# A change to a kernel

A Trainium2 kernel in Tile for eight cores. Each change is traced through the code before it is run; then its result is given, and at the end why.

## The inputs

From the reference program:

~~~python
D_MODEL = 1024
BATCH = 1
SEQ = 1024
DEPTH = 2
HEAD_DIM = 64
DIFF_HEADS = D_MODEL // (4 * HEAD_DIM)
FOX_HEADS = D_MODEL // (2 * HEAD_DIM)
DIFF_QK = DIFF_HEADS * 2 * HEAD_DIM
DIFF_V = DIFF_HEADS * 2 * HEAD_DIM
FOX_QK = FOX_HEADS * HEAD_DIM
FOX_V = FOX_HEADS * HEAD_DIM
ATTN_IN_SPLIT = (DIFF_QK, DIFF_QK, DIFF_V, FOX_QK, FOX_QK, FOX_V, FOX_HEADS)
ATTN_IN_WIDTH = sum(ATTN_IN_SPLIT)
ATTN_OUT_WIDTH = DIFF_V + FOX_V
Q_BLOCK = 128
FORGET_BIAS_INIT = 3.0
RNN_BLOCK_W = 128
RNN_WIDTH = (4 * D_MODEL // 3) // RNN_BLOCK_W * RNN_BLOCK_W
RNN_BLOCKS = RNN_WIDTH // RNN_BLOCK_W
CONV_WIDTH = 4
RG_C = 8.0
D_FF = 4 * D_MODEL
PLE_DIM = 256
N_ATTN_LAYERS = (DEPTH + 1) // 2
N_REC_LAYERS = DEPTH // 2
NORM_EPS = 1e-6
SUBLN_EPS = 1e-5
kernel_name = "hybrid_diff_fox_rglru_block"
~~~

## The kernel

This version passes the check below.

~~~python
import math
import numpy as np
import ml_dtypes
from concourse import mybir
import concourse.bass as bass
from concourse.libnrt import PhysicalAddress, get_dma_mask_from_physical, logical_to_physical_core_id
from concourse.kernels.custom_comms.operand import DstId, remote_transfer
BF = mybir.dt.bfloat16
F32 = mybir.dt.float32
ACT = mybir.ActivationFunctionType
ALU = mybir.AluOpType
AX = mybir.AxisListType
ET = mybir.EngineType
G8 = [list(range(8))]
NEG = -1.0e30
LAM0 = 0.8 - 0.6 * math.exp(0.0)
RING = 16
NENG = 8
def input_shard_spec():
    tok = ("core_a", "core_b", "hbm")
    return {"x": (None, tok, None), "p": (None, None, tok, None)}
def _phys(logical, node_id_4):
    return logical_to_physical_core_id(logical, node_id_4, trn_type="TRN2")
def _to_rank0(arm):
    rank = arm.logical % 8
    dst = _phys(arm.logical - rank, arm.node_id_4)
    free = get_dma_mask_from_physical(int(arm) % 128, dst)
    engines = [e for e in range(16) if free >> e & 1][:NENG]
    assert len(engines) == NENG, (arm, free)
    return rank, PhysicalAddress.from_phys(dst), sum(1 << e for e in engines)
def _tables():
    bf = ml_dtypes.bfloat16
    qi = np.arange(128)
    eye = np.eye(128, dtype=np.float32)
    maskN = np.where(qi[None, :] > qi[:, None], NEG, 0.0)
    cb = np.concatenate([eye, maskN, np.ones((128, 128))], axis=1).astype(bf)
    tri = (qi[:, None] <= qi[None, :]).astype(np.float32)
    cf = np.concatenate([tri, np.ones((128, 128)), eye], axis=1).astype(np.float32)
    pc = np.zeros((8, 128, 20), np.float32)
    aug = np.zeros((8, 12, 1024), np.float32)
    tpos = np.arange(1024)
    for r in range(8):
        pc[r, :, 0:8] = (np.arange(8) < r)[None, :]
        if r > 0:
            pc[r, :, 8 + r - 1] = 1.0
        pc[r, :, 16] = 1.0 if r == 0 else 0.0
        pc[r, :, 17] = 0.0 if r == 0 else 1.0
        sl = 2.0 ** (-8.0 * (r // 2 + 1) / 4)
        aug[r, 0:3] = 1.0
        aug[r, 3] = -sl * 128 * (tpos // 128)
        aug[r, 4] = -sl * (tpos % 128)
        aug[r, 6] = sl * 128 * (tpos // 128)
        aug[r, 7] = sl * (tpos % 128)
        aug[r, 9:12] = 1.0
    sel = np.zeros((10, 10, 128), np.float32)
    for n in range(10):
        sel[n, n] = 1.0
    return cb, cf, pc, aug.astype(bf), sel.reshape(10, 1280).astype(bf)
def kernel(tc, ins, outs):
    nc = tc.nc
    PS = bass.MemoryType.PSUM
    cb_np, cf_np, pc_np, aug_np, sel_np = _tables()
    t_cb = nc.inline_tensor(cb_np, name="cb_tab")
    t_cf = nc.inline_tensor(cf_np, name="cf_tab")
    t_pc = nc.inline_tensor(pc_np, name="pc_tab")
    t_aug = nc.inline_tensor(aug_np, name="aug_tab")
    t_sel = nc.inline_tensor(sel_np, name="sel_tab")
    pid = nc.sync.partition_id()
    with (
        tc.tile_pool(name="cst", bufs=1) as cst,
        tc.tile_pool(name="wst", bufs=RING) as wst,
        tc.tile_pool(name="psa", bufs=4, space=PS) as psa,
        tc.manual_schedule(engines={ET.PE, ET.Activation, ET.DVE, ET.Pool, ET.SP}),
    ):
        _body(tc, nc, ins, outs, cst, wst, psa, pid, t_cb, t_cf, t_pc, t_aug, t_sel)
def _body(tc, nc, ins, outs, cst, wst, psa, pid, t_cb, t_cf, t_pc, t_aug, t_sel):
    V_, S_, P_, T_ = nc.vector, nc.scalar, nc.gpsimd, nc.tensor
    dma = nc.sync.dma_start
    cnt = [0]
    def nm(s):
        cnt[0] += 1
        return f"{s}_{cnt[0]}"
    def pa(shape=(128, 512), dt=F32):
        return psa.tile(list(shape), dt, name=nm("pa"), tag="pa")
    def pb(dt=F32):
        return psb.tile([128, 1024], dt, name=nm("pb"), tag="pb")
    YS = [slice(0, 512), slice(512, 768), slice(768, 1024)]
    def ytiles():
        return [psf.tile([128, 512], F32, name=nm("y"), tag="y")[:, 0:sl.stop - sl.start] for sl in YS]
    def wtile(dt=BF):
        return wst.tile([128, 4096 if dt == BF else 2048], dt, name=nm("w"), tag="w")
    def load_rows(src, r0, nk):
        t = wtile()
        v = t[:, 0:nk * 1024].rearrange("p (k n) -> p k n", n=1024)
        s = src[r0:r0 + nk * 128, :].rearrange("(k p) n -> p k n", p=128)
        for k in range(nk):
            dma(out=v[:, k], in_=s[:, k])
        return v
    def load_cols(src, c0, n, then=None):
        t = wtile()
        v = t[:, 0:8 * n].rearrange("p (k n) -> p k n", n=n)
        s = src[:, c0:c0 + n].rearrange("(k p) n -> p k n", p=128)
        for k in range(0, 8, 2):
            dma(out=v[:, k:k + 2], in_=s[:, k:k + 2])
            if k == 2 and then is not None:
                then()
        return v
    def exchange(i, out, in_, **pat):
        inc = cc.remote_dma_broadcast_einops(out, in_, remote_sem=cc.sems[i], **pat)
        cc.wait_inc(cc.sems[i], inc, acquire=[out])
    gscr = cst.tile([128, 8], BF, name="gscr")
    gscr32 = cst.tile([128, 1], F32, name="gscr32")
    def gate_loads(i, src):
        dma(out=gscr[:, i:i + 1] if src.dtype == BF else gscr32[:], in_=src)
    def filler(n, rhs):
        ps = pa()
        for _ in range(n):
            T_.matmul(ps[:], ident, rhs, start=True, stop=True)
    sA = tc.tile_pool(name="sA", bufs=1)
    sa = sA.__enter__()
    evD = sa.tile([128, 8, 128], BF, name="evD")
    evF = sa.tile([128, 8, 64], BF, name="evF")
    evH = cst.tile([128, 8, 30], BF, name="evH")
    evC = cst.tile([128, 8, 20], F32, name="evC")
    xgt = [wtile(), wtile()]
    xg = [xgt[j // 2][:, (j % 2) * 2048:(j % 2 + 1) * 2048].rearrange("p (r f) -> p r f", r=8) for j in range(4)]
    ccm = tc.collective(replica_groups=G8, shared_outs=xg + [evD[:], evF[:], evH[:], evC[:]], sems=8)
    cc = ccm.__enter__()
    wqk = sa.tile([128, 8, 256], BF, name="wqk")
    wv = sa.tile([128, 8, 193], BF, name="wv")
    def wcols(c0):
        return ins["attn_w_in"][0, :, c0].rearrange("(k p) n -> p k n", p=128)
    xo = cst.tile([128, 1024], BF, name="xo")
    cb = cst.tile([128, 384], BF, name="cb")
    ident, mN, onesb = cb[:, 0:128], cb[:, 128:256], cb[:, 256:384]
    prow0 = sa.tile([8, 128], BF, name="prow0")
    dma(out=xo[:], in_=ins["x"][0, :, :])
    dma(out=cb[:], in_=t_cb[:, :])
    dma(out=prow0[:], in_=ins["ln_mix_pre"][0, :].rearrange("(k p) -> k p", p=128))
    dma(out=wqk[:, :, 0:64], in_=wcols(bass.ds(pid * 64, 64)))
    dma(out=wqk[:, :, 64:128], in_=wcols(bass.ds(pid * 64 + 1536, 64)))
    dma(out=wqk[:, :, 128:192], in_=wcols(bass.ds(pid * 64 + 512, 64)))
    dma(out=wqk[:, :, 192:256], in_=wcols(bass.ds(pid * 64 + 2048, 64)))
    qTd = sa.tile([70, 1024], BF, name="qTd")
    kTd = sa.tile([70, 1024], BF, name="kTd")
    qTf = sa.tile([70, 1024], BF, name="qTf")
    kTf = sa.tile([70, 1024], BF, name="kTf")
    dma(out=qTd[64:70, :], in_=t_aug[bass.ds(pid, 1), 0:6, :].rearrange("o r t -> (o r) t"))
    dma(out=kTd[64:70, :], in_=t_aug[bass.ds(pid, 1), 6:12, :].rearrange("o r t -> (o r) t"))
    gbc = cst.tile([128, 6, 1024], BF, name="gbc")
    for i, (n, l) in enumerate([("ple_norm", 0), ("ple_norm", 1), ("ln_mix_post", 0), ("ln_mlp_post", 0), ("ln_mix_post", 1), ("ln_mlp_post", 1)]):
        dma(out=gbc[0:1, i, :], in_=ins[n][l:l + 1, :])
    mineX = [sa.tile([128, 256], BF, name=f"mineX{j}") for j in range(4)]
    S_.preload_act_table_set("natural_log_exp_and_others")
    eps6 = cst.tile([128, 1], F32, name="eps6")
    V_.memset(eps6[:], 1e-6)
    tiny = cst.tile([128, 1], F32, name="tiny")
    V_.memset(tiny[:], 1e-30)
    mhalf = cst.tile([128, 8], F32, name="mhalf")
    V_.memset(mhalf[:], -0.5)
    zeros8 = cst.tile([128, 8], F32, name="zeros8")
    V_.memset(zeros8[:], 0.0)
    kc = sa.tile([128, 8, 70], BF, name="kc")
    qc = sa.tile([128, 8, 70], BF, name="qc")
    P_.memset(kc[:], 0.0)
    P_.memset(qc[:], 0.0)
    P_.memset(kc[:, :, 67:70], 1.0)
    P_.memset(qc[:, :, 64:67], 1.0)
    junk = sa.tile([128, 1024], BF, name="junk", tag="jk")
    ss = sa.tile([128, 2], F32, name="ss")
    rs = sa.tile([128, 1], F32, name="rs")
    V = sa.tile([128, 8, 193], BF, name="V")
    z18 = sa.tile([128, 18], F32, name="z18")
    g0 = sa.tile([128, 8], F32, name="g0")
    S_.activation(junk[:, 0:512], xo[:, 0:512], ACT.Square, scale=1.0 / 32, accum_out=ss[:, 0:1])
    V_.scalar_tensor_tensor(junk[:, 512:1024], xo[:, 512:1024], 1.0 / 1024, xo[:, 512:1024], op0=ALU.mult, op1=ALU.mult, accum_out=ss[:, 1:2])
    V_.scalar_tensor_tensor(rs[:], ss[:, 0:1], 1e-6, ss[:, 1:2], op0=ALU.add, op1=ALU.add)
    P_.tensor_tensor(rs[:], rs[:], mhalf[:, 0:1], ALU.pow)
    pp0 = pa((128, 8), BF)
    T_.transpose(pp0[:], prow0[:], cb[0:8, 0:8])
    V_.tensor_copy(g0[:], pp0[:])
    filler(4, xo[:, 0:512])
    rsh = sa.tile([128, 1], BF, name="rsh")
    rsl = sa.tile([128, 1], F32, name="rsl")
    dgh = sa.tile([128, 128], BF, name="dgh")
    dgl = sa.tile([128, 128], BF, name="dgl")
    V_.tensor_copy(rsh[:], rs[:])
    V_.tensor_scalar(dgh[:], ident, rs[:], None, op0=ALU.mult)
    V_.tensor_tensor(rsl[:], rs[:], rsh[:], ALU.subtract)
    V_.tensor_scalar(dgl[:], ident, rsl[:], None, op0=ALU.mult)
    for j in range(4):
        hp = pa((128, 256))
        for i in range(2):
            k = 2 * j + i
            T_.matmul(hp[:, i * 128:(i + 1) * 128], xo[:, k * 128:(k + 1) * 128], dgh[:], start=(i == 0), stop=False)
            T_.matmul(hp[:, i * 128:(i + 1) * 128], xo[:, k * 128:(k + 1) * 128], dgl[:], start=False, stop=(i == 1))
        for i in range(2):
            k = 2 * j + i
            if j % 2 == 0:
                V_.tensor_scalar(mineX[j][:, i * 128:(i + 1) * 128], hp[:, i * 128:(i + 1) * 128], g0[:, k:k + 1], None, op0=ALU.mult)
            else:
                S_.mul(mineX[j][:, i * 128:(i + 1) * 128], hp[:, i * 128:(i + 1) * 128], g0[:, k:k + 1])
        exchange(j, xg[j], mineX[j][:], repeat="R p f -> S p R f")
    filler(4, xo[:, 0:512])
    for i in range(6):
        P_.partition_broadcast(gbc[:, i, :], gbc[0:1, i, :])
    P_.tensor_scalar(ss[:], ss[:], 1.0, 0.0, op0=ALU.mult, op1=ALU.add)
    gate_loads(0, mineX[3][:, 0:1])
    dma(out=wv[:, :, 64:65], in_=wcols(bass.ds(pid + 3072, 1)))
    dma(out=wv[:, :, 0:64], in_=wcols(bass.ds(pid * 64 + 2560, 64)))
    dma(out=wv[:, :, 65:193], in_=wcols(bass.ds((pid // 2) * 128 + 1024, 128)))
    prow = sa.tile([128, 128], BF, name="prow")
    V_.memset(prow[:], 0.0)
    dma(out=prow[0:8, :], in_=ins["ln_mix_pre"][1, :].rearrange("(k p) -> k p", p=128))
    dma(out=prow[16:32, :], in_=ins["ln_mlp_pre"][:, :].rearrange("l (k p) -> (l k) p", p=128))
    dma(out=prow[32:72, :], in_=ins["rec_conv_w"][0, :, :].rearrange("t (k p) -> (t k) p", p=128))
    dma(out=prow[72:82, :], in_=ins["rec_a_param"][0:1, :].rearrange("o (k p) -> (o k) p", p=128))
    dma(out=prow[82:83, :], in_=ins["diff_subln"][0:1, :])
    dma(out=prow[83:93, :], in_=ins["rec_conv_b"][0:1, :].rearrange("o (k p) -> (o k) p", p=128))
    bfg = sa.tile([128, 1], BF, name="bfg")
    dma(out=bfg[:], in_=ins["attn_b_forget"][0:1, bass.ds(pid, 1)].to_broadcast([128, 1]))
    cf = cst.tile([128, 384], F32, name="cf")
    dma(out=cf[:], in_=t_cf[:, :])
    tri32, ones32, id32 = cf[:, 0:128], cf[:, 128:256], cf[:, 256:384]
    lqk = cst.tile([128, 4, 64], BF, name="lqk")
    for i, n in enumerate(["diff_lambda_q1", "diff_lambda_k1", "diff_lambda_q2", "diff_lambda_k2"]):
        dma(out=lqk[:, i, :], in_=ins[n][0:1, :].to_broadcast([128, 64]))
    wout = [load_rows(ins["attn_w_out"][0], 0, 4), load_rows(ins["attn_w_out"][0], 512, 4)]
    wproj = wtile()[:].rearrange("p (l k n) -> p l k n", l=2, k=2)
    for l in range(2):
        dma(out=wproj[:, l], in_=ins["ple_w_proj"][l, :, :].rearrange("(k p) n -> p k n", p=128))
    pl = cst.tile([128, 2, 256], BF, name="pl")
    dma(out=pl[:], in_=ins["p"][:, 0, :, :].rearrange("l t c -> t l c"))
    pcm = cst.tile([128, 20], F32, name="pcm")
    dma(out=pcm[:], in_=t_pc[bass.ds(pid, 1), :, :].rearrange("o p f -> (o p) f"))
    bias3 = cst.tile([128, 2, 128], BF, name="bias3")
    P_.memset(bias3[:], 0.0)
    for i, n in enumerate(["rec_bx", "rec_ba"]):
        dma(out=bias3[0:10, i, :], in_=ins[n][0, :].rearrange("(n p) -> n p", p=128))
    sel = cst.tile([128, 10, 128], BF, name="sel")
    P_.memset(sel[:], 0.0)
    dma(out=sel[0:10, :, :], in_=t_sel[:, :].rearrange("r (n t) -> r n t", n=10))
    qks = {}
    for qk in range(2):
        for half in range(2):
            qks[qk, half] = pa()
    for j in range(4):
        for qk in range(2):
            for i in range(2):
                for half in range(2):
                    T_.matmul(qks[qk, half][:].rearrange("p (r t) -> p r t", r=4), wqk[:, 2 * j + i, qk * 128:(qk + 1) * 128],
                              xg[j][:, half * 4:half * 4 + 4, i * 128:(i + 1) * 128], start=(j == 0 and i == 0), stop=(j == 3 and i == 1))
    def evac(eng, dst, qk, half, lo):
        o, i = dst[0:64, half * 512:half * 512 + 512], qks[qk, half][lo:lo + 64, :]
        if eng is S_:
            S_.mul(o, i, 0.125 if qk == 0 else 1.0)
        else:
            V_.tensor_scalar(o, i, 0.125 if qk == 0 else 1.0, None, op0=ALU.mult)
    sP = tc.tile_pool(name="sP", bufs=3)
    sp = sP.__enter__()
    psB = tc.tile_pool(name="psb", bufs=2, space=bass.MemoryType.PSUM)
    psb = psB.__enter__()
    zp = pb()
    def z_mm(j):
        for i in range(2):
            for tb in range(8):
                T_.matmul(zp[:, tb:tb + 1], xg[j][:, tb, i * 128:(i + 1) * 128], wv[:, 2 * j + i, 64:65],
                          start=(j == 0 and i == 0 and tb == 0), stop=(j == 3 and i == 1 and tb == 7))
    evac(V_, qTd, 0, 1, 0)
    evac(S_, qTd, 0, 0, 0)
    evac(V_, kTd, 1, 0, 0)
    evac(S_, kTd, 1, 1, 0)
    evac(V_, qTf, 0, 0, 64)
    evac(S_, kTf, 1, 0, 64)
    evac(V_, qTf, 0, 1, 64)
    evac(S_, kTf, 1, 1, 64)
    z_mm(0)
    z_mm(1)
    def v_x(tb):
        ps = pa()
        for k in range(8):
            T_.matmul(ps[:, 0:193], xg[k // 2][:, tb, (k % 2) * 128:(k % 2 + 1) * 128], wv[:, k, :], start=(k == 0), stop=(k == 7))
        S_.copy(V[:, tb, :], ps[:, 0:193])
        P_.memset(V[:, tb, 64:65], 1.0)
    pcol = cst.tile([128, 128], F32, name="pcol")
    g_mix1 = pcol[:, 0:8]
    g_mlp = [pcol[:, 16:24], pcol[:, 24:32]]
    bf32 = sa.tile([128, 1], F32, name="bf32")
    e18 = sa.tile([128, 18], F32, name="e18")
    def pcol_prep():
        pp = pa((128, 128), BF)
        T_.transpose(pp[:], prow[:], ident)
        V_.tensor_copy(pcol[:], pp[:])
        V_.tensor_copy(bf32[:], bfg[:])
    def fox_prep0():
        V_.tensor_scalar(z18[:, 0:8], zp[:, 0:8], bf32[:], None, op0=ALU.add)
        V_.tensor_copy(z18[:, 8:18], pcol[:, 72:82])
    def fox_ln():
        S_.activation(e18[:], z18[:], ACT.Abs)
        S_.activation(e18[:], e18[:], ACT.Exp, scale=-1.0)
        S_.activation(e18[:], e18[:], ACT.Ln, bias=1.0)
    lf = sa.tile([128, 18], F32, name="lf")
    ex = sa.tile([128, 8], F32, name="ex")
    cc32 = sa.tile([128, 8], F32, name="cc32")
    ls4 = cst.tile([128, 10], F32, name="ls4")
    def fox_prep1():
        V_.scalar_tensor_tensor(lf[:], z18[:], 0.0, e18[:], op0=ALU.min, op1=ALU.subtract)
        V_.tensor_scalar(ls4[:], lf[:, 8:18], 4.0, None, op0=ALU.mult)
        V_.memset(ex[:, 0:1], 0.0)
        V_.tensor_tensor_scan(ex[:, 1:8], lf[:, 0:7], zeros8[:, 0:7], 0.0, op0=ALU.add, op1=ALU.add)
        cps = pa((128, 8), F32)
        T_.matmul(cps[:], tri32, lf[:, 0:8], start=True, stop=False)
        T_.matmul(cps[:], ones32, ex[:], start=False, stop=True)
        return cps
    def fox_prep2(cps):
        V_.tensor_copy(cc32[:], cps[:])
        for i in range(3):
            P_.tensor_copy(qc[:, :, 67 + i], cc32[:])
            P_.tensor_scalar(kc[:, :, 64 + i], qc[:, :, 67 + i], -1.0, None, op0=ALU.mult)
            if i < 2:
                P_.tensor_tensor(cc32[:], cc32[:], qc[:, :, 67 + i], ALU.subtract)
    def fox_prep3(cols, dst, copy):
        rp = pa((128, 1024), BF)
        for b in range(8):
            T_.transpose(rp[0:70, b * 128:(b + 1) * 128], cols[:, b, :], ident)
        copy(dst[64:70, :], rp[64:70, :])
    mineD = sa.tile([128, 8, 128], BF, name="mineD")
    mineF = sa.tile([128, 8, 64], BF, name="mineF")
    db = sa.tile([128, 4, 128], BF, name="db")
    oT = sa.tile([128, 8, 128], BF, name="oT")
    blocks = [(0, i) for i in (7, 6, 0, 5, 1, 4, 2, 3)] + [(1, i) for i in range(7, -1, -1)]
    st = {}
    def a_nat(b):
        m, i = blocks[b]
        qT, kT = ((qTd, kTd), (qTf, kTf))[m]
        w = (i + 1) * 128
        q = qT[0:70, i * 128:(i + 1) * 128]
        sn = pb()
        for c in range(0, w, 512):
            e = min(c + 512, w)
            T_.matmul(sn[:, c:e], q, kT[0:70, c:e], start=True, stop=(e != w))
        T_.matmul(sn[:, w - 128:w], ident, mN, start=False, stop=True)
        nmx = sp.tile([128, 1], F32, name=nm("nmx"), tag="nmx")
        V_.tensor_reduce(nmx[:], sn[:, 0:w], axis=AX.X, op=ALU.max, negate=True)
        pN = sp.tile([128, 1024], BF, name=nm("pN"), tag="pN")
        S_.activation(pN[:, 0:w], sn[:, 0:w], ACT.Exp, bias=nmx[:])
        st[b] = (w, pN)
    def a_tr(b):
        w, pN = st[b]
        tT = pa((128, 1024), BF)
        for c in range(0, w, 128):
            T_.transpose(tT[:, c:c + 128], pN[:, c:c + 128], ident)
        pT = sp.tile([128, 1024], BF, name=nm("pT"), tag="pT", bufs=3)
        V_.tensor_copy(pT[:, 0:w], tT[:, 0:w])
        st[b] = (w, pT)
    def a_pv(b):
        m, i = blocks[b]
        w, pT = st.pop(b)
        c0, vw, sc, oc, mine = ((64, 129, 0, 1, mineD), (0, 65, 64, 0, mineF))[m]
        o = pa((128, 256), F32)
        for j in range(i + 1):
            T_.matmul(o[:, 0:vw], pT[:, j * 128:(j + 1) * 128], V[:, j, c0:c0 + vw], start=(j == 0), stop=(j == i))
        rc = sp.tile([128, 1], F32, name=nm("rc"), tag="rc")
        V_.reciprocal(rc[:], o[:, sc:sc + 1])
        S_.mul(mine[:, i, :], o[:, oc:oc + vw - 1], rc[:])
    nlam = cst.tile([128, 1], F32, name="nlam")
    sg8 = cst.tile([128, 1], F32, name="sg8")
    lt = sa.tile([128, 2, 64], F32, name="lt")
    lsum = sa.tile([128, 2], F32, name="lsum")
    def lam_prep(part):
        if part == 0:
            P_.tensor_tensor(lt[:], lqk[:, 0:4:2, :], lqk[:, 1:4:2, :], ALU.mult)
            P_.tensor_scalar(sg8[:], pcol[:, 82:83], 1.0 - LAM0, 0.0, op0=ALU.mult, op1=ALU.add)
        elif part == 1:
            V_.tensor_reduce(lsum[:], lt[:], axis=AX.X, op=ALU.add)
            S_.activation(lsum[:], lsum[:], ACT.Exp)
        else:
            V_.scalar_tensor_tensor(nlam[:], lsum[:, 1:2], -LAM0, lsum[:, 0:1], op0=ALU.add, op1=ALU.subtract)
    d32 = sa.tile([128, 4, 128], F32, name="d32")
    dsq = sa.tile([128, 4, 128], F32, name="dsq")
    dss = sa.tile([128, 4], F32, name="dss")
    def combine1():
        evv = evD[:].rearrange("p (h m) f -> p h m f", m=2)
        P_.tensor_scalar(d32[:], evv[:, :, 1, :], nlam[:], 0.0, op0=ALU.mult, op1=ALU.add)
        P_.tensor_tensor(d32[:], d32[:], evv[:, :, 0, :], ALU.add)
        P_.tensor_tensor(dsq[:], d32[:], d32[:], ALU.mult)
    def combine2():
        V_.tensor_reduce(dss[:], dsq[:], axis=AX.X, op=ALU.add)
        V_.tensor_scalar(dss[:], dss[:], 1.0 / 128, 1e-5, op0=ALU.mult, op1=ALU.add)
        P_.tensor_tensor(dss[:], dss[:], mhalf[:, 0:4], ALU.pow)
    def combine3():
        V_.tensor_tensor(db[:], d32[:], dss[:].unsqueeze(2).to_broadcast([128, 4, 128]), ALU.mult)
    cps = None
    pre0 = {}
    def load_mlp(l, c):
        return load_cols(ins["mlp_w_up"][l], c * 512, 512), load_rows(ins["mlp_w_down"][l], c * 512, 4)
    pre0[0] = load_mlp(0, 0)
    pre0[1] = load_mlp(0, 1)
    for s in range(19):
        if s == 0:
            pcol_prep()
        if s < 16:
            a_nat(s)
        if s == 0:
            z_mm(2)
            z_mm(3)
            fox_prep0()
        for tb in range(3 * s, min(3 * s + 3, 8)):
            v_x(tb)
        if s == 1:
            fox_ln()
        if s == 2:
            cps = fox_prep1()
        if s == 3:
            fox_prep2(cps)
        if s == 5:
            fox_prep3(kc, kTf, V_.tensor_copy)
        if s == 6:
            fox_prep3(qc, qTf, S_.copy)
        if 2 <= s <= 17:
            a_tr(s - 2)
        if s >= 3:
            a_pv(s - 3)
        if s in (4, 8, 9):
            lam_prep((4, 8, 9).index(s))
        if s == 10:
            exchange(4, evD[:], mineD[:], rearrange="R P S F -> S P R F")
            gate_loads(1, evD[:, 7, 0:1])
            combine1()
    def f_exchange():
        exchange(5, evF[:], mineF[:], rearrange="R P S F -> S P R F")
        gate_loads(2, evF[:, 7, 0:1])
    wu2 = load_cols(ins["mlp_w_up"][0], 1024, 512, then=f_exchange)
    pre0[2] = (wu2, load_rows(ins["mlp_w_down"][0], 1024, 4))
    psB.__exit__(None, None, None)
    psF = tc.tile_pool(name="psf", bufs=4, space=bass.MemoryType.PSUM)
    psf = psF.__enter__()
    ehs = {}
    def ple_a(l, pool):
        tp = pa((128, 256), BF)
        for k in range(2):
            T_.transpose(tp[:, k * 128:(k + 1) * 128], pl[:, l, k * 128:(k + 1) * 128], ident)
        pT2 = pool.tile([128, 256], BF, name=nm("plT"))
        V_.tensor_copy(pT2[:], tp[:])
        return pT2
    def ple_b(l, pool, pT2):
        ej = pool.tile([128, 1024], BF, name=nm("ej"), tag="jk")
        es = pool.tile([128, 2], F32, name=nm("es"))
        eps = [pa(), pa()]
        for hf in range(2):
            sl = slice(hf * 512, (hf + 1) * 512)
            for k in range(2):
                T_.matmul(eps[hf][:], pT2[:, k * 128:(k + 1) * 128], wproj[:, l, k, sl], start=(k == 0), stop=(k == 1))
            S_.activation(ej[:, sl], eps[hf][:], ACT.Square, scale=1.0 / 32, accum_out=es[:, hf:hf + 1])
        return eps, es
    def ple_c(l, eps, es):
        er = cst.tile([128, 1024], BF, name=nm("er"))
        r1 = cst.tile([128, 1], F32, name=nm("er1"))
        for hf in range(2):
            sl = slice(hf * 512, (hf + 1) * 512)
            V_.tensor_tensor(er[:, sl], eps[hf][:], gbc[:, l, sl], ALU.mult)
        V_.scalar_tensor_tensor(r1[:], es[:, 0:1], eps6[:], es[:, 1:2], op0=ALU.add, op1=ALU.add)
        P_.tensor_tensor(r1[:], r1[:], mhalf[:, 0:1], ALU.pow)
        ehs[l] = (er, r1)
    def ple_scale(l):
        er, r1 = ehs[l]
        V_.tensor_scalar(er[:], er[:], r1[:], 0.5, op0=ALU.mult, op1=ALU.mult)
    combine2()
    pT0 = ple_a(0, sa)
    combine3()
    filler(3, wout[0][:, 0, 0:512])
    tpf = pa((128, 512), BF)
    for k in range(4):
        T_.transpose(tpf[:, k * 128:(k + 1) * 128], evF[:, 2 * k:2 * k + 2, :].rearrange("p a b -> p (a b)"), ident)
    S_.copy(oT[:, 4:8, :], tpf[:].rearrange("p (k t) -> p k t", k=4))
    ep0 = ple_b(0, sa, pT0)
    m = ytiles()
    def out_half(hf, first):
        for y, sl in zip(m, YS):
            for k in range(4):
                T_.matmul(y, oT[:, 4 * hf + k, :], wout[hf][:, k, sl], start=(first and k == 0), stop=(not first and k == 3))
    out_half(1, True)
    tpd = pa((128, 512), BF)
    for k in range(4):
        T_.transpose(tpd[:, k * 128:(k + 1) * 128], db[:, k, :], ident)
    V_.tensor_scalar(oT[:, 0:4, :], tpd[:].rearrange("p (k t) -> p k t", k=4), sg8[:], None, op0=ALU.mult)
    out_half(0, False)
    ple_c(0, *ep0)
    sP.__exit__(None, None, None)
    sA.__exit__(None, None, None)
    sB = tc.tile_pool(name="sB", bufs=1)
    sb = sB.__enter__()
    class H:
        pass
    def evac_T(hT, tp, q, gain):
        dst = hT[:, 2 * q:2 * q + 2, :]
        src = tp[:].rearrange("p (k t) -> p k t", k=2)
        if gain is None:
            if q % 2 == 0:
                V_.tensor_copy(dst, src)
            else:
                S_.copy(dst, src)
        elif q % 2 == 0:
            V_.tensor_tensor(dst, src, gain[:, 2 * q:2 * q + 2].unsqueeze(2).to_broadcast([128, 2, 128]), ALU.mult)
        else:
            for k in range(2):
                S_.mul(hT[:, 2 * q + k, :], tp[:, k * 128:(k + 1) * 128], gain[:, 2 * q + k:2 * q + k + 1])
    def tr_q(hb, q):
        tp = pa((128, 256), BF)
        for k in range(2):
            kk = 2 * q + k
            T_.transpose(tp[:, k * 128:(k + 1) * 128], hb[:, kk * 128:(kk + 1) * 128], ident)
        return tp
    def post_norm(y, g, h, hb, epst, gain, warm=0, keep=True):
        hp = [pa(), pa()]
        for k in range(8):
            T_.matmul(hp[k // 4][:, (k % 4) * 128:(k % 4 + 1) * 128], hb[:, k * 128:(k + 1) * 128], ident, start=(k % 4 == 0), stop=False)
        s3 = sb.tile([128, 3], F32, name=nm("s3"))
        r = sb.tile([128, 2], F32, name=nm("r"))
        jk = sb.tile([128, 1024], BF, name=nm("jk"), tag="jk")
        yg = sb.tile([128, 1024], BF, name=nm("yg"), tag="yg", bufs=2)
        def sq(i):
            S_.activation(jk[:, YS[i]], y[i], ACT.Square, scale=1.0 / 32, accum_out=s3[:, i:i + 1])
        def ym(i):
            V_.tensor_tensor(yg[:, YS[i]], y[i], g[:, YS[i]], ALU.mult)
        sq(0)
        ym(1)
        sq(1)
        ym(0)
        sq(2)
        V_.scalar_tensor_tensor(r[:, 0:1], s3[:, 0:1], epst, s3[:, 1:2], op0=ALU.add, op1=ALU.add)
        V_.tensor_tensor(r[:, 1:2], r[:, 0:1], s3[:, 2:3], ALU.add)
        P_.tensor_tensor(r[:, 1:2], r[:, 1:2], mhalf[:, 0:1], ALU.pow)
        ym(2)
        dr = sb.tile([128, 128], BF, name=nm("dr"), tag="dr", bufs=2)
        V_.tensor_scalar(dr[:], ident, r[:, 1:2], None, op0=ALU.mult)
        if warm:
            filler(warm, hb[:, 0:512])
        hT = sb.tile([128, 8, 128], BF, name=nm("hT"), tag="hT", bufs=2)
        for k in range(8):
            T_.matmul(hp[k // 4][:, (k % 4) * 128:(k % 4 + 1) * 128], yg[:, k * 128:(k + 1) * 128], dr[:], start=False, stop=(k % 4 == 3))
        for i in range(2):
            src = hp[0][:, i * 256:(i + 1) * 256].rearrange("p (k t) -> p k t", k=2)
            if gain is None:
                V_.tensor_copy(hT[:, 2 * i:2 * i + 2, :], src)
            else:
                V_.tensor_tensor(hT[:, 2 * i:2 * i + 2, :], src, gain[:, 2 * i:2 * i + 2].unsqueeze(2).to_broadcast([128, 2, 128]), ALU.mult)
        if gain is None:
            for i in range(2):
                S_.copy(hT[:, 4 + 2 * i:6 + 2 * i, :], hp[1][:, i * 256:(i + 1) * 256].rearrange("p (k t) -> p k t", k=2))
        else:
            for k in range(4):
                S_.mul(hT[:, 4 + k, :], hp[1][:, k * 128:(k + 1) * 128], gain[:, 4 + k:5 + k])
        hn = sb.tile([128, 1024], F32, name=nm("h"), tag="h", bufs=2)
        V_.scalar_tensor_tensor(hn[:], yg[:], r[:, 1:2], h[:], op0=ALU.mult, op1=ALU.add)
        if not keep:
            return None, hT, hn
        hbn = sb.tile([128, 1024], BF, name=nm("hb"), tag="hb", bufs=2)
        S_.copy(hbn[:], hn[:])
        return hbn, hT, hn
    def meansq(hb):
        v = sb.tile([128, 1], F32, name=nm("v"))
        jk = sb.tile([128, 1024], BF, name=nm("jk"), tag="jk")
        S_.activation(jk[:], hb[:], ACT.Square, scale=1.0 / 32, accum_out=v[:])
        V_.tensor_scalar(v[:], v[:], 1e-6, None, op0=ALU.add)
        return v
    def mlp(hb, hT, l, side, pre):
        f = ytiles()
        epsv = sb.tile([128, 1], F32, name=nm("epsv"))
        acts = {}
        def down(c, i):
            a, wd = acts[c]
            for j in range(4):
                T_.matmul(f[i], a[:, j * 128:(j + 1) * 128], wd[:, j, YS[i]], start=(c == 0 and j == 0), stop=(c == 7 and j == 3))
        for c in range(8):
            wu, wd = pre[c] if c in pre else load_mlp(l, c)
            a = sb.tile([128, 512], BF, name=nm("a"), tag="act", bufs=3)
            u = pa()
            for i in range(32):
                j, k = (i % 4, i // 4) if c == 0 else (i // 8, i % 8)
                T_.matmul(u[:, j * 128:(j + 1) * 128], wu[:, k, j * 128:(j + 1) * 128], hT[:, k, :], start=(i == 0), stop=(i == 31))
            r = sb.tile([128, 512], F32, name=nm("r"), tag="relu", bufs=2)
            S_.activation(r[:], u[:], ACT.Relu)
            V_.scalar_tensor_tensor(a[:], u[:], 0.0, r[:], op0=ALU.max, op1=ALU.mult)
            acts[c] = (a, wd)
            if c == 1:
                v = meansq(hb)
                V_.scalar_tensor_tensor(epsv[:], v[:], 1e-6, v[:], op0=ALU.mult, op1=ALU.mult)
            if 1 <= c <= 6:
                for i in range(3):
                    down(c - 1, i)
            side(c)
        for i in range(3):
            down(6, i)
            down(7, i)
        return f, epsv
    def ple(hT, he, l, cols, done, last=False):
        wg = [load_rows(ins["ple_w_gate"][l], 0, 4), load_rows(ins["ple_w_gate"][l], 512, 4)]
        t = sb.tile([128, 1280], F32, name=nm("t"), tag="he")[:, 0:1024]
        ob = sb.tile([128, 1024], BF, name=nm("hb"), tag="hb", bufs=2)
        hn = sb.tile([128, 1024], F32, name=nm("h"), tag="h", bufs=2)
        for q, sl in enumerate(cols):
            z = pa((128, sl.stop - sl.start), F32)
            for k in range(8):
                T_.matmul(z[:], hT[:, k, :], wg[k // 4][:, k % 4, sl], start=(k == 0), stop=(k == 7))
            S_.activation(t[:, sl], z[:], ACT.Tanh, scale=0.5)
            V_.tensor_tensor(t[:, sl], t[:, sl], ehs[l][0][:, sl], ALU.mult)
            V_.tensor_tensor(ob[:, sl], t[:, sl], he[:, sl], ALU.add)
            done(q, sl, ob)
        if last:
            return ob, None
        V_.tensor_tensor(hn[:], t[:], he[:], ALU.add)
        return ob, hn
    h1b, h1T, h1 = post_norm(m, gbc[:, 2, :], xo, xo, eps6[:], g_mlp[0], warm=5)
    diagw = wtile()[:].rearrange("p (i t) -> p i t", t=128)
    diagw2 = sb.tile([128, 8, 128], BF, name="diagw2")
    def dgw(i):
        return diagw[:, i, :] if i < 32 else diagw2[:, i - 32, :]
    warm = sb.tile([128, 1], F32, name="warm")
    W3 = sb.tile([128, 10, 3, 3], F32, name="W3")
    P_.memset(W3[:], 0.0)
    for i in range(3):
        for j in range(i, 3):
            P_.tensor_copy(W3[:, :, i, j], pcol[:, 32 + (j - i) * 10:42 + (j - i) * 10])
    p1 = {}
    def side0(c):
        if c == 0:
            ple_scale(0)
        if c == 6:
            S_.activation(warm[:], eps6[:], ACT.Tanh)
        if c == 3:
            p1["a"] = ple_a(1, sb)
        if c == 4:
            p1["b"] = ple_b(1, sb, p1["a"])
            ple_c(1, *p1["b"])
        if c == 5:
            ple_scale(1)
        for i in range(c * 5, c * 5 + 5):
            V_.tensor_scalar(dgw(i), ident, pcol[:, 32 + i:33 + i], None, op0=ALU.mult)
    def add_e(h, l):
        he = sb.tile([128, 1280], F32, name=nm("he"), tag="he", bufs=1)[:, 0:1024]
        V_.tensor_tensor(he[:], h[:], ehs[l][0][:], ALU.add)
        return he
    hes = {}
    def side0b(c):
        side0(c)
        if c == 2:
            hes[0] = add_e(h1, 0)
    f0, ev0 = mlp(h1b, h1T, 0, side0b, pre0)
    _, h2T, he0 = post_norm(f0, gbc[:, 3, :], hes[0], h1b, ev0[:], None, warm=3, keep=False)
    hT3 = sb.tile([128, 8, 128], BF, name="hT3", tag="hT", bufs=2)
    v4 = sb.tile([128, 4], F32, name="v4")
    rtp = {}
    def done0(q, sl, ob):
        if q >= 1:
            p0 = (q - 1) * 256
            S_.activation(jk3[:, p0:p0 + 256], ob[:, p0:p0 + 256], ACT.Square, scale=1.0 / 32, accum_out=v4[:, q - 1:q])
            rtp[q - 1] = tr_q(ob, q - 1)
            evac_T(hT3, rtp[q - 1], q - 1, g_mix1)
    jk3 = sb.tile([128, 1024], BF, name="jk3", tag="jk")
    h3b, h3 = ple(h2T, he0, 0, [slice(q * 256, (q + 1) * 256) for q in range(4)], done0)
    done0(4, None, h3b)
    rst = sb.tile([128, 1], F32, name="rst")
    V_.tensor_reduce(rst[:], v4[:], axis=AX.X, op=ALU.add)
    V_.tensor_scalar(rst[:], rst[:], 1e-6, None, op0=ALU.add)
    P_.tensor_tensor(rst[:], rst[:], mhalf[:, 0:1], ALU.pow)
    dg = sb.tile([128, 128], F32, name="dg")
    V_.tensor_scalar(dg[:], id32, rst[:], None, op0=ALU.mult)
    rb = sb.tile([128, 128], F32, name="rb")
    grp = [(0, 4), (4, 4), (8, 2)]
    w_in = ins["rec_w_in"][0]
    xr = sb.tile([128, 10, 131], BF, name="xr")
    P_.memset(xr[:, :, 0:3], 0.0)
    def rec_mm(c0, n0, nn, wu=None):
        if wu is None:
            wu = load_cols(w_in, c0 + n0 * 128, nn * 128)
        u = pa()
        order = [(j, k) for j in range(nn) for k in range(8)] if c0 + n0 != 1280 else [(j, k) for k in range(8) for j in range(nn)]
        for i, (j, k) in enumerate(order):
            T_.matmul(u[:, j * 128:(j + 1) * 128], wu[:, k, j * 128:(j + 1) * 128], hT3[:, k, :], start=(i == 0), stop=(i == len(order) - 1))
        return u[:, 0:nn * 128].rearrange("p (n t) -> p n t", n=nn)
    def rbv(nn):
        return rb[:].unsqueeze(1).to_broadcast([128, nn, 128])
    us = [rec_mm(1280, *grp[0])]
    rbp = pa((128, 128), F32)
    T_.matmul(rbp[:], ones32, dg[:], start=True, stop=True)
    V_.tensor_copy(rb[:], rbp[:])
    for i, (n0, nn) in enumerate(grp):
        u = us[0] if i == 0 else rec_mm(1280, n0, nn)
        V_.tensor_tensor(xr[:, n0:n0 + nn, 3:131], u, rbv(nn), ALU.mult)
    mineH = sb.tile([128, 30], BF, name="mineH")
    V_.tensor_copy(mineH[:].rearrange("p (n t) -> p n t", t=3), xr[:, :, 128:131])
    wgx = wtile()[:, 0:2560].rearrange("p (g n j) -> p g n j", g=2, n=10)
    dma(out=wgx[:, 0], in_=ins["rec_wx"][0].rearrange("n i j -> i n j"))
    dma(out=wgx[:, 1], in_=ins["rec_wa"][0].rearrange("n i j -> i n j"))
    wys = [load_cols(w_in, n0 * 128, nn * 128) for (n0, nn) in grp]
    exchange(6, evH[:], mineH[:], repeat="R p f -> S p R f")
    gate_loads(3, evH[:, 7, 0:1])
    wro = [load_rows(ins["rec_w_out"][0], 0, 4), load_rows(ins["rec_w_out"][0], 512, 4), load_rows(ins["rec_w_out"][0], 1024, 2)]
    pre1 = {0: load_mlp(1, 0)}
    f5 = lambda: wtile(F32)[:, 0:1280].rearrange("p (n t) -> p n t", n=10)
    yz, tx, la, tl, aD = f5(), f5(), f5(), f5(), f5()
    wu1 = load_cols(ins["mlp_w_up"][1], 512, 512)
    ygel = sb.tile([128, 10, 128], BF, name="ygel")
    S_.activation(warm[:], eps6[:], ACT.Exp)
    yev = sb.tile([128, 1280], F32, name="yev", tag="he")[:].rearrange("p (n t) -> p n t", n=10)
    def ymm(i):
        return rec_mm(0, *grp[i], wys[i])
    def ybranch(i, u):
        n0, nn = grp[i]
        V_.tensor_tensor(yev[:, n0:n0 + nn, :], u, rbv(nn), ALU.mult)
    xc = sb.tile([128, 10, 128], BF, name="xc")
    cu = []
    for (n0, nn) in grp:
        u = pa()
        for j in range(nn):
            n = n0 + j
            o = u[:, j * 128:(j + 1) * 128]
            for t in range(4):
                T_.matmul(o, dgw(t * 10 + n), xr[:, n, t:t + 128], start=(t == 0), stop=(t == 3))
        cu.append(u[:, 0:nn * 128].rearrange("p (n t) -> p n t", n=nn))
        V_.tensor_tensor(xc[:, n0:n0 + nn, :], cu[-1], pcol[:, 83 + n0:83 + n0 + nn].unsqueeze(2).to_broadcast([128, nn, 128]), ALU.add)
    hsel = sb.tile([128, 30, 8], F32, name="hsel")
    halo = sb.tile([128, 10, 3], F32, name="halo")
    hw = sb.tile([128, 10, 3, 3], F32, name="hw")
    corr = sb.tile([128, 10, 3], F32, name="corr")
    V_.tensor_tensor(hsel[:], evH[:].rearrange("p r f -> p f r"), pcm[:, 8:16].unsqueeze(1).to_broadcast([128, 30, 8]), ALU.mult)
    V_.tensor_reduce(halo[:], hsel[:].rearrange("p (n t) r -> p n t r", t=3), axis=AX.X, op=ALU.add)
    V_.tensor_tensor(hw[:], halo[:].unsqueeze(2).to_broadcast([128, 10, 3, 3]), W3[:], ALU.mult)
    V_.tensor_reduce(corr[:], hw[:], axis=AX.X, op=ALU.add)
    V_.tensor_tensor(corr[:], corr[:], pcol[:, 83:93].unsqueeze(2).to_broadcast([128, 10, 3]), ALU.add)
    for i, (n0, nn) in enumerate(grp):
        V_.tensor_tensor(xc[:, n0:n0 + nn, 0:3], cu[i][:, :, 0:3], corr[:, n0:n0 + nn, :], ALU.add)
    mineC = sb.tile([128, 20], F32, name="mineC")
    a0 = sb.tile([128, 10], F32, name="a0")
    sla = sb.tile([128, 10], F32, name="sla")
    gp = {}
    def gate_bias(gi, i):
        n0, nn = grp[i]
        gp[gi, i] = psf.tile([128, 512], F32, name=nm("y"), tag="y") if gi == 1 else pa()
        T_.matmul(gp[gi, i][:, 0:nn * 128], bias3[:, gi, :], sel[:, n0:n0 + nn, :].rearrange("p n t -> p (n t)"), start=True, stop=False)
    def gate(gi, i):
        n0, nn = grp[i]
        u = gp[gi, i]
        for j in range(nn):
            T_.matmul(u[:, j * 128:(j + 1) * 128], wgx[:, gi, n0 + j, :], xc[:, n0 + j, :], start=False, stop=(j == nn - 1))
        return u[:, 0:nn * 128].rearrange("p (n t) -> p n t", n=nn)
    gs = [slice(n0, n0 + nn) for (n0, nn) in grp]
    def flat(t, sl):
        return t[:, sl, :].rearrange("p n t -> p (n t)")
    def stage1(i):
        sl, nn = gs[i], grp[i][1]
        uv = gate(1, i)
        S_.activation(la[:, sl, :], uv, ACT.Tanh, scale=0.5)
        V_.scalar_tensor_tensor(la[:, sl, :], la[:, sl, :], 1.0, ls4[:, sl].unsqueeze(2).to_broadcast([128, nn, 128]), op0=ALU.add, op1=ALU.mult)
    def stage2(i):
        sl = gs[i]
        S_.activation(aD[:, sl, :], la[:, sl, :], ACT.Exp)
        S_.activation(tl[:, sl, :], la[:, sl, :], ACT.Tanh)
        P_.tensor_tensor(yz[:, sl, :], aD[:, sl, :], aD[:, sl, :], ALU.mult)
        P_.tensor_copy(a0[:, sl], aD[:, sl, 0])
        P_.memset(aD[:, sl, 0:1], 0.0)
    def stage3(i):
        sl = gs[i]
        V_.scalar_tensor_tensor(tl[:, sl, :], yz[:, sl, :], 1.0, tl[:, sl, :], op0=ALU.add, op1=ALU.mult)
    def stage4(i):
        sl = gs[i]
        gate_bias(0, i)
        uv = gate(0, i)
        S_.activation(tx[:, sl, :], uv, ACT.Tanh, scale=0.5)
    def stage5(i):
        sl = gs[i]
        V_.scalar_tensor_tensor(tx[:, sl, :], tx[:, sl, :], 1.0, xc[:, sl, :], op0=ALU.add, op1=ALU.mult)
    def suml(i):
        sl = gs[i]
        V_.tensor_reduce(sla[:, sl], la[:, sl, :], axis=AX.X, op=ALU.add)
    def first(i):
        sl = gs[i]
        P_.tensor_tensor(tl[:, sl, 0], tl[:, sl, 0], pcm[:, 17:18].to_broadcast([128, sl.stop - sl.start]), ALU.mult)
        P_.tensor_tensor(tl[:, sl, 0], tl[:, sl, 0], pcm[:, 16:17].to_broadcast([128, sl.stop - sl.start]), ALU.subtract)
    for i in range(3):
        gate_bias(1, i)
    ybranch(0, ymm(0))
    stage1(0)
    stage1(1)
    stage2(0)
    suml(0)
    stage1(2)
    suml(1)
    stage2(1)
    stage3(0)
    first(0)
    suml(2)
    stage2(2)
    stage4(0)
    stage4(1)
    stage4(2)
    S_.activation(mineC[:, 0:10], sla[:], ACT.Exp)
    P_.tensor_tensor(mineC[:, 0:10], mineC[:, 0:10], pcm[:, 17:18].to_broadcast([128, 10]), ALU.mult)
    stage3(1)
    first(1)
    stage5(0)
    stage3(2)
    first(2)
    stage5(1)
    stage5(2)
    yu = {i: ymm(i) for i in (1, 2)}
    hl = yz
    for sl in gs:
        S_.activation(tl[:, sl, :], tl[:, sl, :], ACT.Sqrt, scale=-0.25, bias=tiny[:])
    S_.activation(warm[:], eps6[:], ACT.Gelu_apprx_tanh)
    for i, sl in enumerate(gs):
        n0, nn = grp[i]
        (V_ if i == 0 else P_).tensor_tensor(tx[:, sl, :], tx[:, sl, :], tl[:, sl, :], ALU.mult)
        V_.tensor_tensor_scan(flat(hl, sl), flat(aD, sl), flat(tx, sl), 0.0, op0=ALU.mult, op1=ALU.add)
    V_.tensor_copy(mineC[:, 10:20], hl[:, :, 127])
    exchange(7, evC[:], mineC[:], repeat="R p f -> S p R f")
    gate_loads(4, evC[:, 7, 0:1])
    pre1[1] = (wu1, load_rows(ins["mlp_w_down"][1], 512, 4))
    ybranch(1, yu[1])
    ybranch(2, yu[2])
    for sl in gs:
        S_.activation(ygel[:, sl, :], yev[:, sl, :], ACT.Gelu_apprx_tanh)
    filler(8, ygel[:, 0:4, :].rearrange("p n t -> p (n t)"))
    filler(6, ygel[:, 4:8, :].rearrange("p n t -> p (n t)"))
    hy = sb.tile([128, 10, 128], BF, name="hy")
    cAH = sb.tile([128, 20, 8], F32, name="cAH")
    car = sb.tile([128, 80], F32, name="car")
    csel = sb.tile([128, 10, 8], F32, name="csel")
    cx = sb.tile([128, 10], F32, name="cx")
    P_.tensor_tensor(csel[:], pcm[:, 8:16].unsqueeze(1).to_broadcast([128, 10, 8]), a0[:].unsqueeze(2).to_broadcast([128, 10, 8]), ALU.mult)
    V_.tensor_copy(cAH[:], evC[:].rearrange("p r n -> p n r"))
    V_.tensor_tensor_scan(car[:], cAH[:, 0:10, :].rearrange("p n r -> p (n r)"), cAH[:, 10:20, :].rearrange("p n r -> p (n r)"), 0.0, op0=ALU.mult, op1=ALU.add)
    V_.tensor_tensor(csel[:], car[:].rearrange("p (n r) -> p n r", r=8), csel[:], ALU.mult)
    V_.tensor_reduce(cx[:], csel[:], axis=AX.X, op=ALU.add)
    ccm.__exit__(None, None, None)
    m2 = ytiles()
    def rout(n, i):
        T_.matmul(m2[i], hy[:, n, :], wro[n // 4][:, n % 4, YS[i]], start=(n == 0), stop=(n == 9))
    V_.tensor_tensor(tx[:, :, 0], tx[:, :, 0], cx[:], ALU.add)
    for g, sl in enumerate(gs):
        n0, nn = grp[g]
        V_.tensor_tensor_scan(flat(hl, sl), flat(aD, sl), flat(tx, sl), 0.0, op0=ALU.mult, op1=ALU.add)
        V_.tensor_tensor(hy[:, sl, :], hl[:, sl, :], ygel[:, sl, :], ALU.mult)
        if g < 2:
            for n in range(n0, n0 + nn):
                for i in range(3):
                    rout(n, i)
    for i in range(3):
        for n in range(8, 10):
            rout(n, i)
    h4b, h4T, h4 = post_norm(m2, gbc[:, 4, :], h3, h3b, eps6[:], g_mlp[1], warm=5)
    evO = []
    OS = [slice(q * 256, (q + 1) * 256) for q in range(4)]
    def side1(c):
        if c == 2:
            hes[1] = add_e(h4, 1)
        if c in (5, 6):
            for q in range(2):
                w = OS[len(evO)].stop - OS[len(evO)].start
                evO.append(wtile()[:, 0:8 * w].rearrange("p (r f) -> p r f", r=8))
                P_.memset(evO[-1], 0.0)
    f1, ev1 = mlp(h4b, h4T, 1, side1, pre1)
    narm = 128 if all(_phys(c, 0) == _phys(c, 1) for c in range(128)) else 512
    with tc.collective(replica_groups=G8, shared_outs=evO, sems=4) as cc:
        _, h5T, he1 = post_norm(f1, gbc[:, 5, :], hes[1], h4b, ev1[:], None, warm=3, keep=False)
        ob, _ = ple(h5T, he1, 1, OS, lambda q, sl, ob: None, last=True)
        for arm in tc.SwitchCoreId([ET.Pool], n=narm):
            rank, pa0, engines = _to_rank0(arm)
            if rank == 0:
                cc.wait_entry_barrier(synchronizes=evO)
                for q in range(4):
                    cc.wait_inc(cc.sems[q], 7 * NENG, acquire=[evO[q]])
            else:
                for q, sl in enumerate(OS):
                    cc.remote_dma_fused([remote_transfer(dst_ids=[DstId(rid=pa0.rid, pnc=pa0.pnc)], dma_engine_mask=engines,
                                                         remote_sem=cc.sems[q].sem, src=ob[:, sl], dst=evO[q][:, rank, :])])
        with tc.If(pid == 0):
            for q, sl in enumerate(OS):
                dma(out=outs[0][0, 128:1024, sl].rearrange("(r p) f -> p r f", p=128), in_=evO[q][:, 1:8, :])
                if q % 2 == 0:
                    dma(out=outs[0][0, 0:128, q * 256:q * 256 + 512], in_=ob[:, q * 256:q * 256 + 512])
    sB.__exit__(None, None, None)
    psF.__exit__(None, None, None)
~~~

## The check

Each version is built for the chip and then run in the instruction-level simulator with its race detector on. The run must end, and the outputs must be finite and agree with the reference within bounds. A version can fail by a data race, a semaphore race, a deadlock, NaN or inf, wrong values, a read of memory that it has not written, or a refusal by the build. The simulator fills memory that was never written with NaN and refuses most reads of bytes that still belong to an earlier tile. Tile gives a tile its slot at its first write; tiles of one tag take their slots in the order in which the code first writes them, while other ready work may be reordered; a deadlock over slots is found when the kernel is built.

## Change 1, to the kernel above

~~~diff
--- before.py
+++ after.py
@@ -101,9 +101,9 @@
         v = t[:, 0:8 * n].rearrange("p (k n) -> p k n", n=n)
         s = src[:, c0:c0 + n].rearrange("(k p) n -> p k n", p=128)
         for k in range(0, 8, 2):
+            if k == 4 and then is not None:
+                then()
             dma(out=v[:, k:k + 2], in_=s[:, k:k + 2])
-            if k == 2 and then is not None:
-                then()
         return v
     def exchange(i, out, in_, **pat):
         inc = cc.remote_dma_broadcast_einops(out, in_, remote_sem=cc.sems[i], **pat)
@@ -396,6 +396,7 @@
         return load_cols(ins["mlp_w_up"][l], c * 512, 512), load_rows(ins["mlp_w_down"][l], c * 512, 4)
     pre0[0] = load_mlp(0, 0)
     pre0[1] = load_mlp(0, 1)
+    wu2 = load_cols(ins["mlp_w_up"][0], 1024, 512)
     for s in range(19):
         if s == 0:
             pcol_prep()
@@ -426,12 +427,12 @@
         if s == 10:
             exchange(4, evD[:], mineD[:], rearrange="R P S F -> S P R F")
             gate_loads(1, evD[:, 7, 0:1])
+            pre0[2] = (wu2, load_rows(ins["mlp_w_down"][0], 1024, 4))
             combine1()
     def f_exchange():
         exchange(5, evF[:], mineF[:], rearrange="R P S F -> S P R F")
         gate_loads(2, evF[:, 7, 0:1])
-    wu2 = load_cols(ins["mlp_w_up"][0], 1024, 512, then=f_exchange)
-    pre0[2] = (wu2, load_rows(ins["mlp_w_down"][0], 1024, 4))
+    f_exchange()
     psB.__exit__(None, None, None)
     psF = tc.tile_pool(name="psf", bufs=4, space=bass.MemoryType.PSUM)
     psf = psF.__enter__()
@@ -552,9 +553,12 @@
             for k in range(4):
                 S_.mul(hT[:, 4 + k, :], hp[1][:, k * 128:(k + 1) * 128], gain[:, 4 + k:5 + k])
         hn = sb.tile([128, 1024], F32, name=nm("h"), tag="h", bufs=2)
-        V_.scalar_tensor_tensor(hn[:], yg[:], r[:, 1:2], h[:], op0=ALU.mult, op1=ALU.add)
+        def part(sl):
+            V_.scalar_tensor_tensor(hn[:, sl], yg[:, sl], r[:, 1:2], h[:, sl], op0=ALU.mult, op1=ALU.add)
+            return hn[:, sl]
         if not keep:
-            return None, hT, hn
+            return None, hT, part
+        part(slice(0, 1024))
         hbn = sb.tile([128, 1024], BF, name=nm("hb"), tag="hb", bufs=2)
         S_.copy(hbn[:], hn[:])
         return hbn, hT, hn
@@ -599,17 +603,21 @@
         t = sb.tile([128, 1280], F32, name=nm("t"), tag="he")[:, 0:1024]
         ob = sb.tile([128, 1024], BF, name=nm("hb"), tag="hb", bufs=2)
         hn = sb.tile([128, 1024], F32, name=nm("h"), tag="h", bufs=2)
+        hs = {0: he(cols[0])}
         for q, sl in enumerate(cols):
             z = pa((128, sl.stop - sl.start), F32)
             for k in range(8):
                 T_.matmul(z[:], hT[:, k, :], wg[k // 4][:, k % 4, sl], start=(k == 0), stop=(k == 7))
             S_.activation(t[:, sl], z[:], ACT.Tanh, scale=0.5)
             V_.tensor_tensor(t[:, sl], t[:, sl], ehs[l][0][:, sl], ALU.mult)
-            V_.tensor_tensor(ob[:, sl], t[:, sl], he[:, sl], ALU.add)
+            V_.tensor_tensor(ob[:, sl], t[:, sl], hs[q], ALU.add)
             done(q, sl, ob)
+            if not last:
+                V_.tensor_tensor(hn[:, sl], t[:, sl], hs[q], ALU.add)
+            if q + 1 < len(cols):
+                hs[q + 1] = he(cols[q + 1])
         if last:
             return ob, None
-        V_.tensor_tensor(hn[:], t[:], he[:], ALU.add)
         return ob, hn
     h1b, h1T, h1 = post_norm(m, gbc[:, 2, :], xo, xo, eps6[:], g_mlp[0], warm=5)
     diagw = wtile()[:].rearrange("p (i t) -> p i t", t=128)
@@ -694,13 +702,13 @@
     dma(out=wgx[:, 0], in_=ins["rec_wx"][0].rearrange("n i j -> i n j"))
     dma(out=wgx[:, 1], in_=ins["rec_wa"][0].rearrange("n i j -> i n j"))
     wys = [load_cols(w_in, n0 * 128, nn * 128) for (n0, nn) in grp]
+    wro = [load_rows(ins["rec_w_out"][0], 0, 4)]
     exchange(6, evH[:], mineH[:], repeat="R p f -> S p R f")
     gate_loads(3, evH[:, 7, 0:1])
-    wro = [load_rows(ins["rec_w_out"][0], 0, 4), load_rows(ins["rec_w_out"][0], 512, 4), load_rows(ins["rec_w_out"][0], 1024, 2)]
+    wro += [load_rows(ins["rec_w_out"][0], 512, 4), load_rows(ins["rec_w_out"][0], 1024, 2)]
     pre1 = {0: load_mlp(1, 0)}
     f5 = lambda: wtile(F32)[:, 0:1280].rearrange("p (n t) -> p n t", n=10)
     yz, tx, la, tl, aD = f5(), f5(), f5(), f5(), f5()
-    wu1 = load_cols(ins["mlp_w_up"][1], 512, 512)
     ygel = sb.tile([128, 10, 128], BF, name="ygel")
     S_.activation(warm[:], eps6[:], ACT.Exp)
     yev = sb.tile([128, 1280], F32, name="yev", tag="he")[:].rearrange("p (n t) -> p n t", n=10)
@@ -814,8 +822,10 @@
         (V_ if i == 0 else P_).tensor_tensor(tx[:, sl, :], tx[:, sl, :], tl[:, sl, :], ALU.mult)
         V_.tensor_tensor_scan(flat(hl, sl), flat(aD, sl), flat(tx, sl), 0.0, op0=ALU.mult, op1=ALU.add)
     V_.tensor_copy(mineC[:, 10:20], hl[:, :, 127])
-    exchange(7, evC[:], mineC[:], repeat="R p f -> S p R f")
-    gate_loads(4, evC[:, 7, 0:1])
+    def c_exchange():
+        exchange(7, evC[:], mineC[:], repeat="R p f -> S p R f")
+        gate_loads(4, evC[:, 7, 0:1])
+    wu1 = load_cols(ins["mlp_w_up"][1], 512, 512, then=c_exchange)
     pre1[1] = (wu1, load_rows(ins["mlp_w_down"][1], 512, 4))
     ybranch(1, yu[1])
     ybranch(2, yu[2])
~~~

### Trace

1. Hunks in order.
 - `load_cols`: `then()` now runs before the `k == 4` DMA instead of after the `k == 2` DMA.
 - `wu2` load: before the `s` loop, without `then`; tag `w`, 16 slots.
 - `s == 10`: the third `mlp_w_down` load now follows `gate_loads(1, ...)`; tag `w`.
 - `f_exchange()` is called directly; semaphore 5, `evF`, `gscr` column 2.
 - `post_norm`: the residual add moves into closure `part(sl)`. With `keep=False` that closure is returned instead of `hn`; tag `h`, operand `h`.
 - `ple`: `he` is now called per 256-column slice, before and between the loop trips; tags `he`, `hb`, `h`.
 - `wro`: the first load precedes exchange 6 and the other two follow its gate.
 - `wu1`: loaded after the final scan instead of before `ygel`, with `c_exchange` in the middle; semaphore 7, `evC`.

2. `load_cols`. The loop is `range(0, 8, 2)`, so k = 0, 2, 4, 6. Old order: DMA 0, DMA 2, `then`, DMA 4, DMA 6. New order: the same. The four DMAs still cover `v[:, 0:8]`, so the matmuls that read `wu[:, k, ...]` find all eight blocks written.

3. `wu2` and the ring. Is there a slot before the loop? First writes so far are `xgt` 2, `wout` 2, `wproj` 1, `pre0[0]` 2 and `pre0[1]` 2, which is 9. `wu2` makes 10, and the down weights at s = 10 make 11. That is below `RING = 16`, so no release is needed. `pre0[2]` is set at s = 10 and first read in `mlp` at c = 2, through `pre[c] if c in pre`. The name and shape are unchanged.

4. Exchanges 4 and 5. Exchange 4 keeps `cc.sems[4]`, its source `mineD` and its destination `evD`. Exchange 5 reads `mineF`, whose last block is written by `a_pv(15)` at s = 18, and `f_exchange()` is called after the loop. `gate_loads` still reads `evD[:, 7, 0:1]` and `evF[:, 7, 0:1]` after `acquire=[out]`. Each semaphore still has one exchange, so no second increment can meet either wait.

5. `part` when `keep` is true. `part(slice(0, 1024))` issues the old full-width instruction, then `S_.copy(hbn[:], hn[:])` reads it. Nothing changes for h1 and h4.

6. `part` when `keep=False`, layer 0. The call is `post_norm(f0, gbc[:, 3, :], hes[0], h1b, ev0[:], None, warm=3, keep=False)`, so `h` in the closure is `hes[0]`. Who owns those bytes? `add_e` makes it with `sb.tile([128, 1280], F32, name=nm("he"), tag="he", bufs=1)`, first written in `side0b(2)`. Tag `he` therefore has exactly one slot, and `hes[0]` holds it until its last reader.

7. Which tile of tag `he` is next? In `ple`, `t = sb.tile([128, 1280], F32, name=nm("t"), tag="he")[:, 0:1024]`. Pool `sB` is opened with `bufs=1`, so this is the same single slot. The `tile()` call takes nothing. The first write is `S_.activation(t[:, sl], z[:], ACT.Tanh, scale=0.5)` in trip q = 0.
 In the old code the only read of `hes[0]` was the full-width add inside `post_norm`, issued before `ple` began. That reader could finish, and the slot passed to `t`.

8. The new order by hand for layer 0, with cols of 256:
 - Before the loop: `hs = {0: he(cols[0])}` reads `hes[0][:, 0:256]` on VectorE.
 - q = 0: matmuls into `z`; Tanh writes `t[:, 0:256]` on ScalarE and needs the `he` slot; VectorE multiplies `t` by `ehs`, writes `ob` and then `hn[:, 0:256]`; then `hs[1] = he(cols[1])` reads `hes[0][:, 256:512]`.
 - q = 1: Tanh writes `t[:, 256:512]`; at its end `he(cols[2])` reads `hes[0][:, 512:768]`.
 - q = 2: at its end `he(cols[3])` reads `hes[0][:, 768:1024]`, the last read of `hes[0]`.
 - q = 3: no further call, since `q + 1 < len(cols)` is false.

9. Can the release of `hes[0]` come before the first Tanh? The release depends on every accessor of the tile, and three of them (slices 1, 2, 3) follow that Tanh in the code. They run on VectorE behind `V_.tensor_tensor(t[:, sl], t[:, sl], ehs[l][0][:, sl], ALU.mult)` of q = 0, which needs the Tanh result. The cycle is: Tanh(q=0) waits for the slot; the slot waits for `he(cols[1])`; that add stands behind the q = 0 multiply; the multiply waits for Tanh(q=0).
 Might reordering free it? `tc.manual_schedule(engines={ET.PE, ET.Activation, ET.DVE, ET.Pool, ET.SP})` names VectorE, which points to the written order being kept. Even with some freedom, the slice-1 add would have to be hoisted above the multiply, and so would slices 2 and 3. With the written order kept, no line provides that.

10. Could the different extents of the tiles avoid the conflict? Both are declared [128, 1280] F32, 5120 bytes per partition, and the `[:, 0:1024]` is only a view. Slots are held per tile, not per slice, so freeing columns 0:256 early does not help. Layer 1 repeats the cycle: `hes[1]` is the operand and `ple(h5T, he1, 1, OS, ...)` writes its own `t`.

11. Tag `h`, two slots. Does the split block here too? First writes are h1, then the `hn` of `part`, then the `hn` of `ple` in q = 0. The last read of h1 is `add_e(h1, 0)` at c = 2, so its slot is free for the third. This tag closes.

12. `wro` and `wu1`. At the rec phase the ring holds `diagw`, `wgx`, three `wys`, three `wro` and two of `pre1[0]`, which is 10, plus five `f5` tiles, which is 15. `wu1` is the 16th at worst, and by its new place `diagw` (conv) and `wgx` (`stage4`) have had their last readers. `pre1[1]` is assigned before `mlp(..., pre1)`. `c_exchange` still follows `V_.tensor_copy(mineC[:, 10:20], ...)`, and `evC` is read only later, in `cAH`. No fault here.

13. Weighing. The ring moves and the exchanges close. The one finding is certain on the written order: tag `he` has one slot, `hes[0]` keeps three readers after the first write of `t`, and those readers depend on that write. Deadlocks over slots are found when the kernel is built, so this should be met before any race or value check. The forecast is a deadlock between `hes[0]` and `t` in the first `ple`.

Verdict before the run: it deadlocks (chance of passing: 4 in 100).

### Result

The version deadlocked.

~~~text
concourse.bass_interp.DeadlockException: Deadlock detected!
Tile t_235_1681 (needed by I-1694, InstActivation from kernel.py::611) is waiting for a slot of tag 'he' of pool 'sB' (bufs=1); all of that tag's slots are held by he_189_1268.
If the tiles on a line above must be live at the same time, raise bufs= for their tag or give some of them another tag.
Core 0, ins I-1695, InstTensorTensor from kernel.py::612 deadlocked waiting for instruction I-1694, InstActivation from kernel.py::611 to complete in instruction I-1695
Core 0, ins I-1696, InstTensorTensor from kernel.py::613 deadlocked waiting for instruction I-1695, InstTensorTensor from kernel.py::612 to complete in instruction I-1696
Core 0, ins I-1697, InstTensorTensor from kernel.py::616 deadlocked waiting for instruction I-1695, InstTensorTensor from kernel.py::612 to complete in instruction I-1697
Core 0, ins I-1697, InstTensorTensor from kernel.py::616 deadlocked waiting for instruction I-1696, InstTensorTensor from kernel.py::613 to start in instruction I-1697
Core 0, ins I-1698, InstTensorScalarPtr from kernel.py::557 deadlocked waiting for instruction I-1697, InstTensorTensor from kernel.py::616 to start in instruction I-1698
Core 0, ins I-1708, InstActivation from kernel.py::611 deadlocked waiting for instruction I-1694, InstActivation from kernel.py::611 to start in instruction I-1708
Core 0, ins I-1709, InstTensorTensor from kernel.py::612 deadlocked waiting for instruction I-1708, InstActivation from kernel.py::611 to complete in instruction I-1709
Core 0, ins I-1709, InstTensorTensor from kernel.py::612 deadlocked waiting for instruction I-1698, InstTensorScalarPtr from kernel.py::557 to start in instruction I-1709
Core 0, ins I-1710, InstTensorTensor from kernel.py::613 deadlocked waiting for instruction I-1698, InstTensorScalarPtr from kernel.py::557 to complete in instruction I-1710
Core 0, ins I-1710, InstTensorTensor from concourse/ker
~~~

## Trying a fix

Steps 7 to 10 found it: in the message, t_235_1681 is `t`, he_189_1268 is `hes[0]`, I-1694 the first Tanh, I-1698 the add for `cols[1]`; the end is cut. Per-slice `t` tiles on idle tag `relu` cure both layers; another `he` slot costs 5120 bytes.

~~~diff
--- before.py
+++ after.py
@@ -601,5 +601,4 @@
     def ple(hT, he, l, cols, done, last=False):
         wg = [load_rows(ins["ple_w_gate"][l], 0, 4), load_rows(ins["ple_w_gate"][l], 512, 4)]
-        t = sb.tile([128, 1280], F32, name=nm("t"), tag="he")[:, 0:1024]
         ob = sb.tile([128, 1024], BF, name=nm("hb"), tag="hb", bufs=2)
         hn = sb.tile([128, 1024], F32, name=nm("h"), tag="h", bufs=2)
@@ -609,10 +608,11 @@
             for k in range(8):
                 T_.matmul(z[:], hT[:, k, :], wg[k // 4][:, k % 4, sl], start=(k == 0), stop=(k == 7))
-            S_.activation(t[:, sl], z[:], ACT.Tanh, scale=0.5)
-            V_.tensor_tensor(t[:, sl], t[:, sl], ehs[l][0][:, sl], ALU.mult)
-            V_.tensor_tensor(ob[:, sl], t[:, sl], hs[q], ALU.add)
+            t = sb.tile([128, sl.stop - sl.start], F32, name=nm("t"), tag="relu", bufs=2)
+            S_.activation(t[:], z[:], ACT.Tanh, scale=0.5)
+            V_.tensor_tensor(t[:], t[:], ehs[l][0][:, sl], ALU.mult)
+            V_.tensor_tensor(ob[:, sl], t[:], hs[q], ALU.add)
             done(q, sl, ob)
             if not last:
-                V_.tensor_tensor(hn[:, sl], t[:, sl], hs[q], ALU.add)
+                V_.tensor_tensor(hn[:, sl], t[:], hs[q], ALU.add)
             if q + 1 < len(cols):
                 hs[q + 1] = he(cols[q + 1])
~~~

`hes[l]` keeps `he` while its four slices are read, and no Tanh waits for it. Each `t` takes 1024 bytes of a 2048-byte `relu` slot, so space does not grow. The third `t` waits only for adds of the first slice, already issued. `yev` follows the last `hes[0]` read. The remaining risk is a hidden ordering fault among the moved loads and exchanges. Chance of passing: 88 in 100.

The patched version passed the check.

The run confirms that the per-slice `t` on tag `relu` frees both layers of the slot cycle and that the version holds as a whole; it was not run on a chip, and no moved load or exchange was tested alone. The patch cures the fault and keeps the whole change. It gives up some run-ahead: with two slots, the Tanh of trip q + 2 waits for the adds of trip q.

## Why change 1 failed

A slot passes on only after the last access of the tile that holds it, while the next tile asks for it at its first write; so no remaining read of the old tile may depend on that write. The first half is Tile's release rule, the second is in the check's text. Before the change `tag="he"` was shared as well, but the full-width add in `post_norm` ended the reads of `hes[l]` before `ple` wrote `t`.

On a chip. The build stops while the instructions are being ordered, so no program exists and nothing reaches a chip.

The trace in hindsight. The forecast was right, and steps 6 to 9 decided it.

Step 1 is false in "loaded after the final scan": the `car` scan and three more scans over `hl` follow `wu1`. Nothing rests on it. Step 12 is false in saying that `evC` is read only in `cAH`: `gate_loads(4, evC[:, 7, 0:1])` inside `c_exchange` reads it first. That read follows the exchange, whose `acquire=[out]` covers it, so the step's conclusion stands. Step 9 left open how far `manual_schedule` keeps the written order; the message's "to start" waits between VectorE instructions bear it out.

The recurrence in layer 1 (step 10) never showed by itself, since the build stopped at the first `ple`; the patched version lacks it, because its `t` uses tag `relu` there too. The pass also shows that the moved loads and exchanges of steps 3, 4 and 12, taken together, survive the check.

To carry over. When a full-width read is split into slices issued lazily inside a later loop, check every tile of the same tag first written in that loop: if every slot of the tag is held by a tile with a read left that must wait for the new tile's first write, the kernel deadlocks. With `bufs=1` one such tile is enough.
